# Start-up order of the activation prefetch ahead of the grouped Strassen-style product loop

A Trainium2 kernel in Tile, reviewed for correctness before it was run.

## The reference

~~~python
import numpy as np
def setup_inputs():
    B, S, D = 8, 2048, 2048
    return {
        "x": np.random.randn(B, S, D).astype(np.float32),
        "w": np.random.randn(D, D).astype(np.float32),
    }
def reference(x, w):
    cs = np.cumsum(x, axis=1)
    diff = cs - np.concatenate([np.zeros((cs.shape[0], 1, cs.shape[2]), dtype=np.float32), cs[:, :-1, :]], axis=1)
    return np.matmul(diff, w).astype(np.float32)
import numpy as _np_drawn
_drawn = setup_inputs
def setup_inputs():
    _np_drawn.random.seed(236103818)
    return _drawn()
~~~

## The kernel before

This version deadlocked:

~~~text
DeadlockException: Deadlock detected!
Tile fin_773 (needed by I-774, InstDMACopy from kernel.py::65) is waiting for a slot of tag 'fin' (without tag= or offset=, a tile's tag is its name) of pool 'fin' (bufs=2); all of that tag's slots are held by fin_769, fin_771.
If the tiles on a line above must be live at the same time, raise bufs= for their tag or give some of them another tag.
  line 457, in kernel: with _tile.TileContext(nc) as tc:
~~~

~~~python
from contextlib import ExitStack
import concourse.bass as bass
import concourse.tile as tile
from concourse import bass_isa, bass_utils, mybir
from concourse._compat import with_exitstack
from concourse.bass import ds, ts
from concourse.masks import make_identity
@with_exitstack
def kernel_body(
    ctx: ExitStack,
    tc: tile.TileContext,
    x: bass.AP,
    w: bass.AP,
    out: bass.AP,
):
    nc = tc.nc
    P = 128
    B, S, D = x.shape
    M = B * S
    K = D
    N = D
    KO = K // P
    KH = KO // 2
    NH = N // 2
    NB = 512
    f16 = mybir.dt.float16
    bf16 = mybir.dt.bfloat16
    f32 = mybir.dt.float32
    ADD = mybir.AluOpType.add
    SUB = mybir.AluOpType.subtract
    MUL = mybir.AluOpType.mult
    MAX = mybir.AluOpType.max
    AX = mybir.AxisListType
    COPY = mybir.ActivationFunctionType.Copy
    ABS = mybir.ActivationFunctionType.Abs
    TOP = 2048.0
    ROW = 4000.0
    TINY = 1e-30
    EARLY = 3
    PLAIN = EARLY + 1
    KQ = KO // 4
    x2 = x.rearrange("b s d -> (b s) d")
    out2 = out.rearrange("b s d -> (b s) d")
    const = ctx.enter_context(tc.tile_pool(name="const", bufs=1))
    W = [const.tile([P, 4 * NH], f32, name=f"W{k}") for k in range(KH)]
    whole = [t.rearrange("p (a h n) -> p a h n", a=2, h=2) for t in W]
    pieces = [
        t.bitcast(f16).rearrange("p (i n j c) -> p i j n c", i=4, j=2, c=NB) for t in W
    ]
    B11, T1, B12, T2, B21, T3, B22, T4 = (
        [p[:, i // 2, i % 2] for p in pieces] for i in range(8)
    )
    wmax = const.tile([P, 2 * KO], f32, name="wmax")
    wred = const.tile([P, 1], f32, name="wred")
    uw = const.tile([P, 1], f32, name="uw")
    uinv = const.tile([P, 1], f32, name="uinv")
    fin = ctx.enter_context(tc.tile_pool(name="fin", bufs=2))
    small = ctx.enter_context(tc.tile_pool(name="small", bufs=3))
    xtpools = [
        ctx.enter_context(tc.tile_pool(name=f"xT{r}", bufs=2 + r)) for r in range(2)
    ]
    psum = ctx.enter_context(tc.tile_pool(name="ps", bufs=1, space=bass.MemoryType.PSUM))
    def bring(t):
        xf = fin.tile([P, K], f32, name="fin")
        return xf, nc.sync.dma_start(xf, x2[ds(t * P, P), :])
    def measure(t, xf):
        m = small.tile([P, 1], f32, name="m")
        xT = xtpools[t % 2].tile([P, KO, P], f16, name=f"xT{t % 2}")
        return m, xT, nc.scalar.activation(
            xT.rearrange("p k m -> p (k m)"), xf, ABS, accum_out=m
        )
    def invert(m):
        s = small.tile([P, 1], f32, name="s")
        nc.vector.tensor_scalar(m, m, TINY, 1.0 / ROW, MAX, MUL)
        return s, nc.vector.reciprocal(s, m)
    def narrow(xf, s):
        xh = xf.bitcast(f16)[:, :K]
        return xh, nc.scalar.activation(xh, xf, COPY, scale=s)
    def prepare(t):
        xf, _ = bring(t)
        m, xT, _ = measure(t, xf)
        s, _ = invert(m)
        xh, _ = narrow(xf, s)
        nc.sync.dma_start_transpose(xT, xh)
        return m, xT
    with tc.tile_pool(name="ring", bufs=7) as ring, tc.tile_pool(
        name="o", bufs=3
    ) as opool, tc.tile_pool(name="first", bufs=1) as first, tc.tile_pool(
        name="pv", bufs=1, space=bass.MemoryType.PSUM
    ) as pvpool:
        eye = first.tile([P, P], f32, name="eye")
        make_identity(nc, eye)
        xP = first.tile([P, EARLY, KO, P], bf16, name="xP")
        def resting(q, r):
            return whole[KH - 1 - q][:, r // 2, 1, ds(r % 2 * NB, NB)]
        def load_x(q):
            for r in range(EARLY):
                nc.sync.dma_start(
                    resting(q, r), x2[ds(r * P, P), ds(q * KQ * P, KQ * P)]
                )
        def turn(t, xf, i):
            v = pvpool.tile([P, NB], f32, name=f"V{i % 2}")
            for kk in range(KQ):
                at = ds(kk * P, P)
                nc.tensor.transpose(v[:, at], xf[:, at], eye)
            t = t.rearrange("p k m -> p (k m)")
            if i % 2 == 0:
                nc.scalar.copy(t, v)
            else:
                nc.vector.tensor_copy(t, v)
        def turn_x(q):
            for r in range(EARLY):
                turn(xP[:, r, ds(q * KQ, KQ), :], resting(q, r), q * EARLY + r)
        wb = {}
        def fetch(h, ko):
            wt = whole[ko % KH][:, ko // KH, h, :]
            nc.sync.dma_start(wt, w[ds(ko * P, P), ds(h * NH, NH)])
        def taken(h, ko):
            wt = whole[ko % KH][:, ko // KH, h, :]
            i = h * KO + ko
            b = wb[h, ko] = ring.tile([P, NH], bf16, name="wb")
            nc.scalar.copy(b, wt)
            nc.vector.tensor_reduce(
                wmax[:, i : i + 1], wt, AX.X, MAX, apply_absolute_value=True
            )
        def plain(h, r, ko):
            for n in range(NH // NB):
                nc.tensor.matmul(
                    ps[r][:, ds(n * NB, NB)],
                    xP[:, r, ko, :],
                    wb[h, ko][:, ds(n * NB, NB)],
                    start=(ko == 0),
                    stop=(ko == KO - 1),
                )
        def put(c, rows, columns):
            nc.gpsimd.dma_start(out2[rows, columns], c)
        def plain_out(h, r):
            c = opool.tile([P, NH], f32, name="o")
            if r % 2 == 0:
                nc.scalar.copy(c, ps[r])
            else:
                nc.vector.tensor_copy(c, ps[r])
            done.append((c, ds(r * P, P), ds(h * NH, NH)))
        load_x(0)
        done = []
        for h in range(2):
            ps = [psum.tile([P, NH], f32, name=n) for n in ("X", "Y", "Z")]
            for ko in range(KO - KQ):
                if h == 0 and ko % KQ == 2:
                    load_x(ko // KQ + 1)
                fetch(h, ko)
                if h == 0 and ko % KQ == 0 and ko == 0:
                    turn_x(0)
                taken(h, ko)
                for r in range(EARLY):
                    plain(h, r, ko)
                if h == 0 and ko % KQ == 2:
                    turn_x(ko // KQ + 1)
            if h == 1:
                late, _ = bring(EARLY)
            for ko in range(KO - KQ, KO):
                fetch(h, ko)
            for ko in range(KO - KQ, KO):
                taken(h, ko)
            if h == 1:
                late_x = xtpools[0].tile([P, KO, P], bf16, name="xT0")
                for q in range(4):
                    turn(late_x[:, ds(q * KQ, KQ), :], late[:, ds(q * NB, NB)], q)
                nc.vector.tensor_reduce(wred, wmax, AX.X, MAX)
                last = nc.gpsimd.partition_all_reduce(uw, wred, P, bass_isa.ReduceOp.max)
                nc.vector.tensor_scalar(uw, uw, TINY, 1.0 / TOP, MAX, MUL)
                nc.vector.reciprocal(uinv, uw)
                with tc.issue_after(last.ins):
                    for c, rows, columns in done:
                        put(c, rows, columns)
                done = []
            for r in range(EARLY):
                for ko in range(KO - KQ, KO):
                    plain(h, r, ko)
                plain_out(h, r)
        for c, rows, columns in done:
            put(c, rows, columns)
        def block(dst, a, h, k, engine):
            src = whole[k][:, a, h, :].rearrange("p (n c) -> p n c", c=NB)
            if engine is nc.vector:
                nc.vector.tensor_scalar(dst[k], src, uinv, None, MUL)
            else:
                nc.scalar.activation(dst[k], src, COPY, scale=uinv)
        def less(dst, p, q):
            for k in range(KH):
                nc.vector.tensor_tensor(dst[k], p[k], q[k], SUB)
        for k in range(KH):
            block(B11, 0, 0, k, nc.vector if k % 4 == 3 else nc.scalar)
            block(B12, 0, 1, k, nc.vector)
        got = {PLAIN: prepare(PLAIN), PLAIN + 1: prepare(PLAIN + 1)}
        for k in range(KH):
            block(B21, 1, 0, k, nc.vector)
            block(B22, 1, 1, k, nc.scalar)
        V = [pvpool.tile([P, NB], f32, name=f"V{n}") for n in range(2)]
        X = psum.tile([P, NH], f32, name="X")
        for a in range(2):
            for h in range(2):
                for k in range(KH):
                    for n in range(NH // NB):
                        nc.tensor.matmul(
                            X[:, ds(n * NB, NB)] if h else V[n],
                            late_x[:, a * KH + k, :],
                            ((B11, B12), (B21, B22))[a][h][k][:, n, :],
                            start=(a == 0 and k == 0),
                            stop=(a == 1 and k == KH - 1),
                        )
        rows = ds(EARLY * P, P)
        for n in range(2):
            c = opool.tile([P, NH], f32, name="o")
            nc.scalar.activation(c[:, :NB], V[n], COPY, scale=uw)
            put(c[:, :NB], rows, ds(n * NB, NB))
        c = opool.tile([P, NH], f32, name="o")
        nc.scalar.activation(c, X, COPY, scale=uw)
        put(c, rows, ds(NH, NH))
        less(T1, B12, B11)
        less(T2, B22, T1)
        less(T3, B22, B12)
        less(T4, B21, T2)
    class Part:
        def __init__(self, ap):
            self.all = ap
        def __getitem__(self, k):
            return self.all[:, k // 4, ds(k % 4 * P, P)]
    class Quarter:
        def __init__(self, ap):
            self.all = ap
        def __getitem__(self, k):
            return self.all[:, ds(k * P, P)]
    inpool = ctx.enter_context(tc.tile_pool(name="inner", bufs=1))
    def blocks_of(b, name):
        i = inpool.tile([P, 3, 4, NB], f16, name=name)
        Q1, Q2, Q4 = ([i[:, j, k, :] for k in range(4)] for j in range(3))
        t11, t12, t21, t22 = (
            [t[:, n, :] for t in b[4 * a : 4 * a + 4]] for a in range(2) for n in range(2)
        )
        for dst, p, q in ((Q1, t12, t11), (Q2, t22, Q1), (t12, t22, t12), (Q4, t21, Q2)):
            for k in range(4):
                nc.vector.tensor_tensor(dst[k], p[k], q[k], SUB)
        return t11, t21, t22, Q1, Q2, t12, Q4
    in2 = blocks_of(B21, "in2")
    in4 = blocks_of(T4, "in4")
    class Part:
        def __init__(self, ap):
            self.all = ap
        def __getitem__(self, k):
            return self.all[:, k // 4, ds(k % 4 * P, P)]
        def half(self, n):
            return Quarter(self.all[:, n, :])
    class Quarter:
        def __init__(self, ap):
            self.all = ap
        def __getitem__(self, k):
            return self.all[:, ds(k * P, P)]
    cpool = ctx.enter_context(tc.tile_pool(name="C", bufs=4))
    psum4 = ctx.enter_context(tc.tile_pool(name="ps4", bufs=1, space=bass.MemoryType.PSUM))
    def product(ps, a, b, first):
        for k in range(KH):
            for n in range(NH // NB):
                nc.tensor.matmul(
                    ps[:, ds(n * NB, NB)],
                    a[k],
                    b[k][:, n, :],
                    start=(first and k == 0),
                    stop=(k == KH - 1),
                    skip_group_check=True,
                )
    def product_in(ps, a, b, first):
        for k in range(4):
            nc.tensor.matmul(
                ps, a[k], b[k], start=(first and k == 0), stop=(k == 3), skip_group_check=True
            )
    last = {}
    def after(engine, ask):
        if engine in last:
            with tc.issue_after(last[engine].ins):
                said = ask()
        else:
            said = ask()
        last[engine] = said[-1] if isinstance(said, tuple) else said
        return said
    def both(ps):
        return ps.unsqueeze(1).to_broadcast([P, 2, NB])
    def halves(c):
        return c.rearrange("p (n c) -> p n c", c=NB)
    def keep(dst, ps, scale):
        after("act", lambda: nc.scalar.activation(dst, ps, COPY, scale=scale))
    def add(dst, ps, scale):
        after(
            "dve", lambda: nc.vector.scalar_tensor_tensor(dst, ps, scale, dst, MUL, ADD)
        )
    def put(c, t, h):
        after(
            "sp", lambda: nc.sync.dma_start(out2[ds(t * P, P), ds(h * NH, NH)], c)
        )
    def total(dst, p, q, op):
        after("dve", lambda: nc.vector.tensor_tensor(dst.all, p.all, q.all, op))
    def new_c():
        return cpool.tile([P, NH], f32, name="c")
    def double(name):
        return (psum4 if name == "V" else psum).tile([P, NH], f32, name=name)
    END = M // P
    units = {}
    came = {}
    def fetch_x(t):
        if t < END:
            came[t], _ = after("sp", lambda: bring(t))
    def ready(t):
        if t >= END:
            return
        xf = came.pop(t)
        m, xT, _ = after("act", lambda: measure(t, xf))
        s, _ = after("dve", lambda: invert(m))
        xh, _ = after("act", lambda: narrow(xf, s))
        after("sp", lambda: nc.sync.dma_start_transpose(xT, xh))
        got[t] = m, xT
    def unit(t):
        u = small.tile([P, 1], f32, name="u")
        after("dve", lambda: nc.vector.tensor_scalar(u, got[t][0], uw, None, MUL))
        return u
    def parts(t):
        xT = got[t][1]
        return [
            Part(xT[:, ds(h * KH, KH), :].rearrange("p (n k) m -> p n (k m)", n=2))
            for h in range(2)
        ]
    def sums(t0):
        A11, A12 = parts(t0)
        A21, A22 = parts(t0 + 1)
        S1, S2, S4 = (Part(B12[3 * (t0 // 2 % 2) + j]) for j in range(3))
        total(S1, A21, A22, ADD)
        total(A21, A11, A21, SUB)
        total(S2, S1, A11, SUB)
        total(S4, A12, S2, SUB)
        return S1, S2, A21, S4
    def sums_in(a, b):
        a11, a12, a21, a22 = a.half(0), a.half(1), b.half(0), b.half(1)
        s1, s2, s3, s4 = (Quarter(B12[6 + j // 2][:, j % 2, :]) for j in range(4))
        total(s1, a21, a22, ADD)
        total(s3, a11, a21, SUB)
        total(s2, s1, a11, SUB)
        total(s4, a12, s2, SUB)
        return a11, a12, a22, s1, s2, s3, s4
    def group(t0, X, Y, Z, V):
        g, h = t0, t0 + 2
        q, e = V[:, :NB], V[:, NB:]
        A11g, A12g = parts(g)
        A11h, A12h = parts(h)
        ug, uh = unit(g), unit(h)
        a11, a12, a22, s1, s2, s3, s4 = sums_in(A12g, A12h)
        t11, t21, t22, Q1, Q2, Q3, Q4 = in2
        product(X, A11g, B11, True)
        Cg = new_c()
        keep(Cg, X, ug)
        product(Y, A11h, B11, True)
        Ch = new_c()
        keep(Ch, Y, uh)
        Sg = sums(g)
        y, z = Z[:, :NB], Z[:, NB:]
        product_in(q, a11, t11, True)
        add(Cg[:, :NB], q, ug)
        product_in(y, a12, t21, True)
        add(Cg[:, :NB], y, ug)
        product_in(e, s1, Q1, True)
        product_in(q, s2, Q2, False)
        add(Cg[:, NB:], q, ug)
        ready(h + 1)
        product_in(z, s4, t22, True)
        add(Cg[:, NB:], z, ug)
        add(Cg[:, NB:], e, ug)
        put(Cg, g, 0)
        product_in(y, a22, Q4, True)
        add(Ch[:, :NB], y, uh)
        add(Ch[:, NB:], e, uh)
        product_in(q, s3, Q3, False)
        add(halves(Ch), both(q), uh)
        put(Ch, h, 0)
        ready(g + 4)
        def rest(t, X, S):
            S1, S2, S3, S4 = S
            u0, u1 = (ug, vg) if t == g else (uh, vh)
            product(X, S2, T2, False)
            C12 = new_c()
            keep(C12, X, u0)
            product(Z, S1, T1, True)
            C22 = new_c()
            keep(C22, Z, u1)
            if t == g:
                ready(h + 4)
            else:
                ready(g + 5)
            product(X, S3, T3, False)
            add(C22, X, u1)
            put(C22, t + 1, 1)
            product(Z, S4, B22, False)
            add(C12, Z, u0)
            put(C12, t, 1)
        vg = unit(g + 1)
        Sh = sums(h)
        vh = unit(h + 1)
        fetch_x(h + 4)
        fetch_x(g + 5)
        rest(g, X, Sg)
        A22g, A22h = parts(g + 1)[1], parts(h + 1)[1]
        a11, a12, a22, s1, s2, s3, s4 = sums_in(A22g, A22h)
        fetch_x(h + 5)
        rest(h, Y, Sh)
        fetch_x(g + 8)
        t11, t21, t22, Q1, Q2, Q3, Q4 = in4
        Cg, Ch = new_c(), new_c()
        product_in(q, a11, t11, True)
        keep(Cg[:, :NB], q, vg)
        product_in(X[:, :NB], a12, t21, False)
        product_in(e, s1, Q1, True)
        product_in(q, s2, Q2, False)
        keep(Cg[:, NB:], q, vg)
        product_in(X[:, NB:], s4, t22, False)
        add(Cg[:, NB:], e, vg)
        add(Cg, X, vg)
        put(Cg, g + 1, 0)
        product_in(Y[:, :NB], a22, Q4, False)
        product_in(q, s3, Q3, False)
        keep(halves(Ch), both(q), vh)
        add(Ch[:, NB:], e, vh)
        add(Ch, Y, vh)
        put(Ch, h + 1, 0)
    order = "XYZ"
    for t in (PLAIN + 2, PLAIN + 3, PLAIN + 4):
        fetch_x(t)
    ready(PLAIN + 2)
    for t0 in range(PLAIN, END, 4):
        group(t0, *(double(n) for n in order), double("V"))
        order = order[2] + order[:2]
_INS = ['x', 'w']
_OUTS = [((8, 2048, 2048), 'float32')]
def kernel(**inputs):
    import numpy as _np
    import concourse.bacc as _bacc
    import concourse.tile as _tile
    from concourse import mybir as _mybir
    from concourse.bass_utils import run_bass_kernel_spmd as _run
    nc = _bacc.Bacc("TRN2", target_bir_lowering=False, num_devices=1)
    arrays, args = {}, []
    for name in _INS:
        a = _np.ascontiguousarray(inputs[name])
        if a.dtype.kind in "iu":
            a = a.astype(_np.int64)
        arrays[f"in_{name}_dram"] = a
        args.append(nc.dram_tensor(f"in_{name}_dram", a.shape, _mybir.dt.from_np(a.dtype), kind="ExternalInput").ap())
    for i, (shape, dtype) in enumerate(_OUTS):
        dt = _mybir.dt.from_np(_np.dtype(dtype))
        args.append(nc.dram_tensor(f"out_{i}_dram", shape, dt, kind="ExternalOutput").ap())
    with _tile.TileContext(nc) as tc:
        kernel_body(tc, *args)
    r = _run(nc, [arrays], core_ids=[0])
    got = tuple(r.results[0][f"out_{i}_dram"] for i in range(len(_OUTS)))
    return got[0]
~~~

## The change

The kernel computes `x @ w`, since the difference of the cumulative sum gives `x` back. It uses a two-level Strassen-like scheme on fp16 blocks, with row tiles of `x` loaded through the two-slot `fin` pool, scaled, narrowed and transposed by DMA. The change loads tiles 6 and 7, prepares tile 6, and only then loads tile 8. Tile 6's transposing DMA therefore stands ahead of tile 8's load on the SP queue and frees the slot that the load takes.

~~~diff
--- before.py
+++ after.py
@@ -428,11 +428,12 @@
         add(Ch[:, NB:], e, vh)
         add(Ch, Y, vh)
         put(Ch, h + 1, 0)
     order = "XYZ"
-    for t in (PLAIN + 2, PLAIN + 3, PLAIN + 4):
-        fetch_x(t)
+    fetch_x(PLAIN + 2)
+    fetch_x(PLAIN + 3)
     ready(PLAIN + 2)
+    fetch_x(PLAIN + 4)
     for t0 in range(PLAIN, END, 4):
         group(t0, *(double(n) for n in order), double("V"))
         order = order[2] + order[:2]
 _INS = ['x', 'w']
~~~

## The check

The check is the build for the chip, then a run in the instruction-level simulator with its race detector on. The run must end, and the outputs must be finite and agree with the reference within bounds. The ways it can end:

A. it passes
B. a data race: two accesses to the same memory (SBUF, PSUM or DRAM) that nothing orders, a PSUM bank conflict among them
C. a semaphore race: a wait that different increments can meet, or an increment or clear that is not ordered with a wait and can change what the wait sees
D. deadlock or hang: instructions wait on each other for ever, whether the build finds the cycle, the simulator stops, or the run times out
E. NaN or inf turns up in an output or on the way
F. wrong values: finite, but they differ from the reference by more than the check allows
G. a read of memory that was never written or still holds another tile's data, or an access out of bounds
H. the build refuses the kernel: no space, an operand or instruction that the hardware rules do not allow, or a check of the builder such as low-precision accumulation
I. the chip stops the program with an error

## The review, before the run

**The changed lines, pool `fin` (2 slots).** In the old order, the load of tile 8 stood on the `"sp"` chain ahead of tile 6's `dma_start_transpose`. That load needed the slot which the transpose releases.
- Now the SP order is load 6, load 7, transpose 6, load 8, and that cycle is gone.
- In `group(4)`, `ready(7)` and `ready(8)` issue both transposes before `fetch_x(h + 4)` (10) and `fetch_x(g + 5)` (9).
- `ready(10)` in `rest(g, ...)` precedes `fetch_x(h + 5)` (11), and `ready(9)` in `rest(h, ...)` precedes `fetch_x(g + 8)` (12).
- The next group starts with 11 and 12 loaded and 8, 9 and 10 prepared, the same shape as at entry. At the end, `t < END` and `t >= END` agree, and tile 127 is loaded by the group at 120.

**`xT0` (2 slots).** Tile 6 takes `late_x`'s slot after the late matmuls. Tile 8 takes tile 4's, whose readers (`product(X, A11g, ...)`, `sums_in`, `sums(g)`, the `a11`/`a12` products) all come before `ready(g + 4)`. Tile 10 takes tile 6's after `Sh = sums(h)`. Safe.

**`xT1` (3 slots).** Tiles 5, 7 and 9 fill it. Tile 11 is prepared in the next group, after the last reads of tile 5. Safe.

**`m` (3 slots).** 4, 5 and 6 fill it. 7 and 8 reuse the slots freed by `unit(4)` and `unit(6)`, and 10 and 9 reuse those freed by `unit(5)` and `unit(7)`. Safe. `s` lives only from `invert` to `narrow`.

**`c` (4 slots).** `Cg`, `Ch` and the first `C12`, `C22` fill it. Every later tile takes a slot whose `put` is already earlier on SP. Safe.

**PSUM.** X, Y, Z and V take two banks each, eight in all, and the `pv` pool is closed before `ps4` opens. Each rotated name waits for its predecessor's last reader. No cycle found.

**`u` (3 slots): the place that deserves the least trust.** `small` is opened with `bufs=3`, and `unit` makes `u = small.tile([P, 1], f32, name="u")`, so all units share the tag `u`. One group makes four:
1. `ug, uh = unit(g), unit(h)` takes slots 1 and 2.
2. `vg = unit(g + 1)` takes slot 3.
3. `vh = unit(h + 1)` needs a fourth.

None of the first three is finished at that point. `rest(g, X, Sg)` follows and binds `u0, u1 = (ug, vg)`. It reads `ug` in `keep(C12, X, u0)` and `add(C12, Z, u0)`, and `vg` in `keep(C22, Z, u1)` and `add(C22, X, u1)`. `uh` is read in `rest(h, ...)`, and `vg` again in the final section.

The scheduler cannot reorder its way out. `unit` runs through `after("dve", ...)`, and so do `invert` and `add`. Hence `add(C12, Z, ug)` is chained by `tc.issue_after` behind the write of `vh`.
- The write of `vh` waits for a slot.
- The earliest slot to come free is `ug`'s, after `add(C12, Z, ug)`.
- That add must issue on DVE after the write of `vh`. This is a cycle.

The earlier report would not have shown it. With tile 6's transpose stuck, the matmuls on `A11h` and the DVE chain behind them never got as far as `vh`. With the `fin` cycle removed, the first group now reaches this point, so the build should report a tile of tag `u` waiting in pool `small`.

**Other matters.** Tracing finished in the earlier build, so shapes and operand rules checked while tracing are accepted. SBUF in the main phase is about 128 + 16 + 20 + 24 + 16 = 204 KiB plus small tiles, under the roughly 208 KiB that the Trainium skill's SBUF page gives as usable. Numerics do not matter unless scheduling finishes. fp16 with scaled rows (`ROW`, `TOP`) and fp32 accumulation looks deliberate.

Chances: A 3%, B 1%, C 0.5%, D 92%, E 0.5%, F 1%, G 0.5%, H 1%, I 0.5%.

Forecast: D

## The result

The version deadlocked.

~~~text
DeadlockException: Deadlock detected!
Tile u_895 (needed by I-896, InstTensorScalarPtr from kernel.py::323) is waiting for a slot of tag 'u' (without tag= or offset=, a tile's tag is its name) of pool 'small' (bufs=3); all of that tag's slots are held by u_787, u_789, u_889.
Tile Z_1108 (needed by I-1120, InstMatmult from kernel.py::264) is waiting for a slot of tag 'Z' (without tag= or offset=, a tile's tag is its name) of pool 'ps' (bufs=1); all of that tag's slots are held by Z_785.
Tile V_1111 (needed by I-1160, InstMatmult from kernel.py::274) is waiting for a slot of tag 'V' (without tag= or offset=, a tile's tag is its name) of pool 'ps4' (bufs=1); all of that tag's slots are held by V_786.
Tile Y_1110 (needed by I-1165, InstMatmult from kernel.py::274) is waiting for a slot of tag 'Y' (without tag= or offset=, a tile's tag is its name) of pool 'ps' (bufs=1); all of that tag's slots are held by Y_784.
If the tiles on a line above must be live at the same time, raise bufs= for their tag or give some of them another tag.
  line 458, in kernel: with _tile.TileContext(nc) as tc:
~~~

## The repair

A later version passed the same check. Against the failing version:

~~~diff
--- before.py
+++ after.py
@@ -55,7 +55,7 @@
     uw = const.tile([P, 1], f32, name="uw")
     uinv = const.tile([P, 1], f32, name="uinv")
     fin = ctx.enter_context(tc.tile_pool(name="fin", bufs=2))
-    small = ctx.enter_context(tc.tile_pool(name="small", bufs=3))
+    small = ctx.enter_context(tc.tile_pool(name="small", bufs=6))
     xtpools = [
         ctx.enter_context(tc.tile_pool(name=f"xT{r}", bufs=2 + r)) for r in range(2)
     ]
~~~

## Why

**The fault.** `small` is opened with `bufs=3`, and `unit` creates every per-row scale as `u = small.tile([P, 1], f32, name="u")`. All of them share the tag `u`, which has three slots. One group needs four at once.

**Which tiles they are.** The loop builds the first group's PSUM tiles in the order X, Y, Z, V. The message names `Y_784`, `Z_785` and `V_786`, and the next numbers on tag `u` are `u_787` and `u_789`. These are `ug, uh = unit(g), unit(h)`, the group's first tile-making calls. Next in code order is `vg = unit(g + 1)`, which is `u_889`, then `vh = unit(h + 1)`, which is `u_895`. So the three holders stand earlier in the code than the waiter, all in the first group.

**Why no slot comes free.** After `vh` is written, `rest(g, X, Sg)` still reads `ug` and `vg`, `rest(h, Y, Sh)` reads `uh` and `vh`, and the last section reads `vg` and `vh`. `ug` has the earliest last use, `add(C12, Z, u0)` in `rest(g, ...)`. `unit` and `add` both go through `after("dve", ...)`, whose `tc.issue_after(last[engine].ins)` places each DVE instruction behind the one before it.

- The write of `u_895` waits for `u_787` to be released.
- That release waits for the add.
- The add is chained behind the write of `u_895`.

**The other three lines of the message are consequences.** After `order = order[2] + order[:2]` the second group builds Z, X, Y, V, which fits `Z_1108`, `Y_1110` and `V_1111`. They wait for first-group tiles, earlier in the code, whose last readers are adds chained behind `vh`.

**The change itself.** It did remove the reported `fin` cycle: no `fin` tile is listed now. The four `u` tiles were already in the earlier version. There the stuck transpose of tile 6 held up `sums_in(A12g, A12h)` on the DVE chain, ahead of `vh`, so this wait was not reached.

**The repair.** One line changes, `bufs=3` to `bufs=6` on `small`. It gives `vh` its own slot, so its write no longer depends on a later instruction. This is a cure and does not merely silence the check: the four scales really are live together. That version passed, and the reordered `fetch_x` lines are still in it.

The line also widens the tags `m` and `s`. By the count in the review, three slots serve them, so that part appears to have nothing to do with the fault. By the same kind of count four slots would appear to be enough for `u`: the next group's `ug` and `uh` are chained behind all of this group's DVE reads, and this group's ACT reads of its scales also stand earlier in the code. A version with `bufs=4`, or with a separate tag for `vh`, was not run. The evidence does not settle whether removing the DVE chaining alone would have let the scheduler free `ug` first.

## On a chip

The build stops while scheduling, so no program exists that could do harm on a chip. The cycle is real in the kernel's own order: if the same waits were emitted, VectorE, whose queue the Trainium skill's PSUM page describes as strict FIFO, would stand at the write of `vh` for ever (not run).

## The review in hindsight

The review was right and named the tag, the pool, the waiter and the holders. The deciding step was counting live tiles per tag in one trip of `group` instead of stopping at the changed lines: two units, then `vg`, then `vh`, against `bufs=3`. It then asked whether the scheduler could run an earlier release first, and closed that with the `after("dve", ...)` chain.

It also explained why the earlier report did not show this wait. That explanation was slightly loose. It cites matmuls on `A11h` and "the DVE chain behind them", while the first DVE work to stop is `sums_in(A12g, A12h)`, which reads tile 6's `xT` directly and comes before those matmuls. The forecast does not depend on this.

## What to carry to other kernels

When one slot deadlock is repaired, recount every tag in the code that can now be reached: a report from a run stuck early need not list a cycle further on. For each tag, count the tiles that are live together in one trip, including those made by a helper that always uses the same name. Where instructions are chained in program order on an engine, check whether the last read that frees a slot stands behind the write that needs it.
